# A change to a kernel

A Trainium2 kernel in raw Bass. Each change is traced through the code before it is run; then its result is given, and at the end why.

## The inputs

From the reference program:

~~~python
D_MODEL = 1024
BATCH = 1
SEQ = 256
DEPTH = 2
EPS = 1e-6
D_FF = 2816
CONV_WIDTH = 4
D_RG = D_MODEL // 2
RG_BLOCKS = 8
RG_C = 8.0
ML_HEADS = 4
D_ML = D_MODEL // 2
ML_HEAD_DIM = D_ML // ML_HEADS
ML_CHUNK = 128
D_AB_IN = 2 * D_RG + 4 * D_ML + 2 * ML_HEADS
NSA_HEADS = 16
NSA_GROUPS = 4
NSA_HEAD_DIM = 64
NSA_KV = NSA_GROUPS * NSA_HEAD_DIM
NSA_WIDTH = NSA_HEADS * NSA_HEAD_DIM
CMP_BLOCK = 32
CMP_STRIDE = 16
CMP_HIDDEN = 256
SEL_BLOCK = 64
SEL_TOPN = 8
WINDOW = 256
NSA_QBLOCK = 64
NSA_BRANCHES = 3
D_NSA_IN = NSA_WIDTH + 6 * NSA_KV + NSA_BRANCHES * NSA_HEADS
FORCED_SCORE = 1e6
N_EVEN = (DEPTH + 1) // 2
N_ODD = DEPTH // 2
PLE_DIM = 256
Q_BLOCK = 128
MLA_HEADS = 8
MLA_Q_LORA = 384
MLA_KV_LORA = 256
MLA_NOPE = 64
MLA_ROPE = 32
MLA_V = 64
MLA_QK = MLA_NOPE + MLA_ROPE
ROPE_THETA = 10000.0
GDN_HEADS = 4
GDN_DK = 128
GDN_DV = 128
GDN_CONV = 4
GDN_CHUNK = 64
GDN_KW = GDN_HEADS * GDN_DK
GDN_VW = GDN_HEADS * GDN_DV
GDN_CONV_CH = 2 * GDN_KW + GDN_VW
def setup_inputs(seed=0):
    out = dict(first_inputs(seed))
    for name, value in second_inputs(seed + 1).items():
        if name != "x":
            out[name + "_2"] = value
    return out
def setup_inputs(seed=0):
    import zlib
    import numpy as np
    out = dict(_drawn_inputs(seed))
    spreads = {}
    factors = {'rg_b_r': 8.0,
     'rg_b_i': 8.0,
     'ml_conv_b': 3.748,
     'ml_b_i': 200.0,
     'nsa_pe_k': 5.193,
     'nsa_k_b1': 8.0,
     'nsa_v_b1': 5.232,
     'nsa_b_gate': 2.873,
     'ln_ffn1_2': 3.174,
     'mla_q_a_norm_2': 8.0,
     'mla_kv_a_norm_2': 6.59,
     'mla_q_norm_2': 8.0,
     'mla_k_norm_2': 8.0,
     'gdn_out_norm_2': 10.957,
     'dsa_q_norm_2': 99.048,
     'dsa_k_norm_2': 31.201,
     'dsa_kidx_norm_2': 49.915,
     'ln_ffn2_2': 3.887,
     'ln_ple_2': 161.804}
    for name, (base, spread) in spreads.items():
        noise = np.random.default_rng([zlib.crc32(name.encode()), seed]).standard_normal(out[name].shape)
        drawn = base * np.exp(spread * noise) if base else spread * noise
        out[name] = jnp.asarray(drawn.astype(out[name].dtype))
    for name, factor in factors.items():
        out[name] = (out[name] * factor).astype(out[name].dtype)
    return out
~~~

## The kernel

This version passes the check below. Parts that the changes do not touch are left out, as marked.

~~~python
import numpy as np
import concourse.bass as bass
from concourse import mybir
from collections import namedtuple
from contextlib import ExitStack
F32 = mybir.dt.float32
I32 = mybir.dt.int32
R32 = mybir.dt.float32r
ALU = mybir.AluOpType
ACT = mybir.ActivationFunctionType
AX = mybir.AxisListType
MUL, ADD, SUB, MAX, MIN = ALU.mult, ALU.add, ALU.subtract, ALU.max, ALU.min
# ... lines 13 to 16 left out
NW = 20000
BIG = -1e30
EPS = 1e-6
# ... lines 20 to 25 stand in the diff
    cross = lambda t: [(f"{t}{n}.{half}", 2048, True) for half in range(2) for n in range(2)]
    plain = lambda t, n: [(t, n, False)]
    p = ffn("f1.0")
    p += two("ab_x") + plain("ab_if", 64) + two("ab_q", "ab_k", "ab_v", "ab_g", "ab_o") + cross("ab_w")
# ... lines 30 to 42 left out
VEC = [("ffn1_norm", 16), ("mix_norm", 16), ("ffn2_norm", 16), ("rg_conv_w", 16), ("rg_conv_b", 4), ("rg_b_r", 4),
# ... lines 44 to 69 left out
    def wait_ge(self, *names):
        for name in names if self.e is not None else ():
            sem, val = self.b.at[name]
            if self.met.get(sem, 0) < val:
                self.met[sem] = val
                self.e.wait_ge(self.b.sem[sem], val)
# ... lines 76 to 80 left out
    def done(self, inst, inc, sem=None, by=1):
# ... lines 82 to 89 left out
class Vec(Lane):
    pool = False
    def tt(self, out, a, b, op, inc=None, back=1):
        self.hold(back)
        self.done(self.e and self.e.tensor_tensor(out, a, b, op), inc)
    def ts(self, out, a, s1, s2, op0, op1, inc=None, back=1):
# ... lines 96 to 100 left out
    def stt(self, out, a, s, b, op0, op1, inc=None, back=1):
        self.hold(back)
        self.done(self.e and self.e.scalar_tensor_tensor(out, a, s, b, op0, op1), inc)
    def cp(self, out, a, inc=None, back=1):
        self.hold(back)
        self.done(self.e and self.e.tensor_copy(out, a), inc)
    def rec(self, out, a, inc=None, back=1):
        self.hold(back)
        self.done(self.e and self.e.reciprocal(out, a), inc)
    def red(self, out, a, op, inc=None, back=1, negate=False):
        self.hold(back)
        self.done(self.e and self.e.tensor_reduce(out, a, AX.X, op, negate=negate), inc)
    def scan(self, out, a, b, init, op0, op1, inc=None, back=1):
        self.hold(back)
        self.done(self.e and self.e.tensor_tensor_scan(out, a, b, init, op0, op1), inc)
    def sumsq(self, junk, a, acc, inc=None, back=1):
        self.hold(back)
        self.done(self.e and self.e.tensor_tensor_reduce(out=junk, in0=a, in1=a, scale=1.0, scalar=0.0, op0=MUL, op1=ADD,
                                                         accum_out=acc), inc)
    def least(self, out, a, b, scale, acc, inc=None, back=1):
        self.hold(back)
        self.done(self.e and self.e.tensor_tensor_reduce(out=out, in0=a, in1=b, scale=scale, scalar=3e38, op0=ADD, op1=MIN,
                                                         accum_out=acc), inc)
    def set(self, out, v, inc=None, back=1):
        self.hold(back)
        self.done(self.e and self.e.memset(out, v), inc)
    def max8(self, out, a, inc=None, back=1):
        self.hold(back)
        self.done(self.e and self.e.max(out, a), inc)
    def strike(self, out, m, a, v, inc=None, back=1):
# ... lines 131 to 134 left out
    def rsqrt1(self, y, x, t, inc=None):
        self.tt(t, y, y, MUL)
        self.stt(t, t, 0.5, x, MUL, MUL)
        self.stt(y, t, 1.5, y, SUB, MUL, inc=inc)
    def rsqrt2(self, y, x, t, inc=None):
# ... lines 140 to 142 left out
        self.stt(y, t, 5.0, y, ADD, MUL, inc=inc)
    def rsqrt(self, y, x, t, inc=None):
# ... lines 145 to 147 left out
    def dma(self, dst, src, sem, inc=None):
        self.done(self.e and self.e.dma_start(dst, src), inc, sem, 16)
class Scal(Lane):
    def act(self, out, a, f, inc=None, back=1, **kw):
        self.hold(back)
        self.done(self.e and self.e.activation(out, a, f, **kw), inc)
    def dma(self, dst, src, sem, inc=None):
        self.done(self.e and self.e.dma_start(dst, src), inc, sem, 16)
class Mats(Lane):
    def mm(self, out, l, r, start, stop, inc=None):
        inst = self.e and self.e.matmul(out, l, r, start=start, stop=stop)
        if inc is not None:
            self.done(inst, inc)
    def tr(self, out, a, ident, inc=None):
# ... lines 162 to 164 left out
    def mm3(self, out, lh, ll, rh, rl, start, stop, inc=None):
        self.mm(out, lh, rh, start, False)
        self.mm(out, lh, rl, False, False)
        self.mm(out, ll, rh, False, stop, inc)
class Banks:
    def __init__(self, aps):
        self.aps, self.where = aps, {}
        self.fresh()
    def fresh(self):
        self.q, self.ends, self.before = list(range(len(self.aps))), [()] * len(self.aps), {}
# ... lines 175 to 177 left out
        self.before[use] = self.ends[k]
        return use
    def free(self, use):
        return self.before[use]
# ... lines 182 to 187 left out
Stage = namedtuple("Stage", "pe act dve pool")
def build(nc, wts, vecs, rows4, rowb, cons, rgw, xin, out):
    ctx = ExitStack()
    with ctx:
        sb = lambda n, s, dt=F32: ctx.enter_context(nc.sbuf_tensor(n, s, dt))
        VO, NV = offsets(VEC)
        RO, NR = offsets(ROW)
        CO, NC = offsets(CHIP)
# ... lines 196 to 201 left out
        vt, rt, ct = sb("vt", [128, NV]), sb("rt", [128, NR]), sb("ct", [128, NC])
        r4, r0 = sb("r4", [4, 4]), sb("r0", [4, 128])
        small = sb("small", [128, 1024])
        work = sb("work", [128, NW])
        ps = Banks([ctx.enter_context(nc.psum_tensor(f"ps{i}", [128, 512], F32))[:, :] for i in range(8)])
        book = Book()
        def v3(ap, a):
            return ap.rearrange("p (a b) -> p a b", a=a)
# ... lines 210 to 215 left out
        X = v3(Xt[:, :], 2)
        XB = v3(XBt[:, :], 8)
        XH, XL = XB[:, :, 0:256], XB[:, :, 256:512]
        XF = v3(work[:, 0:2048], 8)
        vec = lambda n, a=0, b=None: vt[:, VO[n][0] + a:VO[n][0] + (VO[n][1] if b is None else b)]
        row = lambda n: rt[:, RO[n][0]:RO[n][0] + RO[n][1]]
        con = lambda n: ct[:, CO[n][0]:CO[n][0] + CO[n][1]]
        hs = lambda h: slice(h * 128, h * 128 + 128)
# ... lines 224 to 236 left out
        WHOLE = [name for name, _, two in PL if two]
        OWN = ("fin_g", "nsa_gt", "nsa_w2", "pl_p_0", "pl_p_1")
# ... lines 239 to 244 stand in the diff
        ONCE = ("nsa_c0", "nsa_c1")
# ... lines 246 to 252 stand in the diff
            return WHOLE[q] if q < len(WHOLE) else None
        def gone(name, part):
            if part == 0 and f"{name}:a" in book.at:
# ... lines 256 to 262 left out
        def wide(name):
            o = POS[name] % 2 * SLOT
            return WH[:, o:o + COLS[name]], WL[:, o:o + COLS[name]]
# ... lines 266 to 287 left out
        def flipped(t, kt):
            return f"{t}.xl{kt // 2}" if kt % 2 else f"{t}.xl{kt // 2}.0"
        def on_pool(name, part):
            return part == 1 and COLS[name] == 2048 and name not in BUSY
        def hi(A, name, which=None):
            for part in (parts(name) if which is None else which) if name else ():
                if part in parts(name) and f"{name}:hi{part}" not in A.mine:
                    wh, _, w = cut(name, part)
                    A.wait_ge(loaded(name, part))
                    if POS[name] >= 2:
                        before = ahead(name, -2)
                        A.wait_ge(gone(before, min(part, parts(before)[-1])))
                    A.act(wh, w, ACT.Copy, inc=f"{name}:hi{part}")
        def lo(E, name, which=None):
            for part in (parts(name) if which is None else which) if name else ():
                if part in parts(name) and f"{name}:lo{part}" not in E.mine and on_pool(name, part) == E.pool:
                    wh, wl, w = cut(name, part)
                    E.wait_ge(f"{name}:hi{part}")
                    E.tt(wl, w, wh.bitcast(F32), SUB, inc=f"{name}:lo{part}")
        def hi_dve(V, name, part):
            wh, _, w = cut(name, part)
            V.wait_ge(loaded(name, part), gone(ahead(name, -2), part))
            V.cp(wh, w, inc=f"{name}:hi{part}")
        def cm_pe(P, piece, t, head=None, between=None):
# ... lines 312 to 314 left out
            for kts in (range(2), range(2, 4), range(4, 8)) if head else (range(8),):
                for u in range(2):
                    P.wait_ge(f"{piece}:lo{u}")
                    for kt in kts:
                        P.wait_ge(flipped(t, kt))
                        ws = slice(u * 1024 + kt * 128, u * 1024 + kt * 128 + 128)
# ... lines 321 to 327 left out
        def tms_pe(P, pieces, nk, n, t, between=None, head=None, halves=False):
# ... lines 329 to 333 left out
            for c, piece in enumerate(pieces):
                wh, wl = wide(piece)
                for js in (range(2), range(2, nk)) if head and c == 0 else (range(nk),):
                    for i in range(2):
                        P.wait_ge(*ps.free(f"{last}/{i}"))
                        if halves and i:
                            P.wait_ge(f"{piece}:lo0", f"{piece}:lo1", *ps.free(f"{last}/b"))
                            for e in range(2):
                                for j in js:
                                    kt, ws = c * nk + j, slice(j * n + e * 256, j * n + e * 256 + 256)
# ... lines 344 to 346 left out
                        for j in js:
                            kt = c * nk + j
                            for part in range((j * n + n - 1) // 1024 + 1):
                                P.wait_ge(f"{piece}:lo{part}")
                            P.wait_ge(flipped(t, kt))
# ... lines 352 to 373 left out
        def in_dve(V, t, q, src, back=1):
# ... lines 375 to 383 left out
        def out_pe(P, t, half, n, i):
# ... lines 385 to 389 left out
            for j in range(4):
                kt, ws = 4 * half + j, slice(j * 512, j * 512 + 512)
# ... lines 392 to 415 left out
        n_ss, n_x, n_r, n_h, n_t, n_q, n_s4, n_s5, n_f = sm(2), sm(2), sm(2), sm(2), sm(2), sm(2), sm(4), sm(4), sm(2)
        DG, RB = work[:, NW - 512:NW - 256], work[:, NW - 256:NW]
        follow = {}
# ... lines 419 to 431 left out
        def flip_act(A, t, g, half, amid=None):
            for q in (2 * half, 2 * half + 1):
                if amid and q % 2:
                    amid(A)
                A.wait_ge(f"{t}.tr{q}")
                for u in range(2):
                    kt = 2 * q + u
                    A.act(XH[:, kt, :], ps[f"{t}.tr{q}"][:, u * 256:u * 256 + 256], ACT.Copy, scale=g[:, kt:kt + 1],
                          inc=f"{t}.xh{q}" if u else None, back=2 if kt else 1)
# ... lines 441 to 446 left out
        def flip_pool(G, t):
            for q in range(4):
                sl = slice(2 * q, 2 * q + 2)
                G.wait_ge(f"{t}.xl{q}")
                G.tt(XF[:, sl, :], XH[:, sl, :].bitcast(F32), XL[:, sl, :].bitcast(F32), ADD, inc=f"{t}.xf" if q == 3 else None,
                     back=2 if q else 1)
        def unscaled(t, g, prev, rows, whole=False):
# ... lines 454 to 460 stand in the diff
                          accum_out=n_s4[:, 2 * half + i:2 * half + i + 1], inc=(f"{t}.sq" if half else f"{t}.sqa") if i else None)
# ... lines 462 to 473 stand in the diff
                    flip_dve(V, t, g, q)
                if q in (4, 5):
                    V.wait_ge(f"{t}.sq")
                    V.tt(n_ss, n_s4[:, 0:2], n_s4[:, 2:4], ADD)
                    V.ts(n_x, n_ss, ROOT / 1024, ROOT * EPS, MUL, ADD)
                    V.rsqrt0(n_r, n_x)
                if q in (4, 6):
                    V.rsqrt1(n_r, n_x, n_t)
                    V.rsqrt2(n_r, n_x, n_t, inc=f"{t}.nr")
                    for i in range(2) if rows else ():
                        V.ts(DG[:, hs(i)], IDN, n_r[:, i:i + 1], None, MUL, None, inc=f"{t}.dg" if i else None, back=1 + i)
            follow[prev] = Stage(pe, act, dve, (lambda G: flip_pool(G, t)) if whole else None)
            return follow[prev]
# ... lines 487 to 513 stand in the diff
                    V.wait_ge(f"{t}.sq2")
                    V.tt(n_ss, n_s5[:, 0:2], n_s5[:, 2:4], ADD)
                    V.ts(n_ss, n_ss, ROOT / 1024, None, MUL, None)
                    V.stt(n_ss, n_x, EPS, n_ss, MUL, ADD)
                    V.rsqrt(n_r, n_ss, n_t, inc=f"{t}.nr")
                    for i in range(2):
# ... lines 520 to 526 stand in the diff
            P.wait_ge(f"{t}.dg", *ps.free(bank))
            P.mm(ps[bank][:, 0:256], ONES, DG, True, True, inc=f"{t}.rb")
            if use is None:
                ps.give(bank, f"{t}.rbe")
        def row_dve(V, t, use=None):
            V.wait_ge(f"{t}.rb")
            V.cp(RB, ps[use or f"{t}.rb"][:, 0:256], inc=f"{t}.rbe")
        def softplus_dve(V, t, step, dst, x, t1, t2, t3, inc=None):
# ... lines 535 to 557 left out
        tA, tB, tC, nl, gfin = sm(4), sm(4), sm(4), sm(4), sm(8)
        keep = fill["small"]
        def params_dve(V, j):
            if j == 5:
                V.wait_ge("vt", "rt", "r4", "ct1", "par.nl")
# ... lines 563 to 573 left out
            if j == 9:
                V.wait_ge("par.nea")
                V.ts(nea[0:4, :], nea[0:4, :], -1.0, None, MUL, None)
                V.ts(dnb[0:4, 0:4], IDN[0:4, 0:4], r4[0:4, 3:4], None, MUL, None)
                V.ts(dnb[0:4, 4:8], IDN[0:4, 0:4], nea[0:4, :], None, MUL, None)
# ... lines 579 to 591 stand in the diff
            SG, H, GU, LW = v3(buf(512), 2), v3(buf(512), 2), v3(buf(1024), 2), v3(buf(1024), 2)
            HH, HL = v3(HHt[:, :], 3), v3(HLt[:, :], 3)
            first = t == "f1.0"
            after = prev in ("ab", "nsa", "ev", "pl0", "od")
            last = f"{t}.{NFF - 1}"
            def down(P, j, n, i):
                piece = f"{t}.{j}"
                wh, wl = wide(piece)
                P.wait_ge(f"{t}.hl{j}", f"{piece}:lo2", *ps.free(f"{t}.acc{i}{n}"), f"{t}.rbe")
                ws = slice(2048 + n * 512, 2560 + n * 512)
                P.mm3(ps[f"{t}.acc{i}{n}"], HH[:, j % 2, hs(i)], HL[:, j % 2, hs(i)], wh[:, ws], wl[:, ws], j == 0, False,
                      inc=f"{piece}:d" if n and i else f"{piece}:d0" if i and j == NFF - 3 else None)
            def down_last(P, n):
# ... lines 605 to 615 stand in the diff
                A.wait_ge(loaded(last, 2), f"{t}.{NFF - 3}:d{'' if n else '0'}")
                A.act(wh[:, s], w[:, s], ACT.Copy, inc=f"{last}:hi2{'' if n else 'a'}")
            def split_last_dve(V, n):
                wh, wl, w = cut(last, 2)
                s = slice(n * 512, n * 512 + 512)
                V.wait_ge(f"{last}:hi2{'' if n else 'a'}")
                V.tt(wl[:, s], w[:, s], wh[:, s].bitcast(F32), SUB, inc=f"{last}:lo2{'' if n else 'a'}")
            def product(P, j, u, kts):
                piece, use = f"{t}.{j}", f"{t}.{'gu'[u]}{j}"
                wh, wl = wide(piece)
                for kt in kts:
                    P.wait_ge(flipped(t, kt))
                    ws = slice(u * 1024 + kt * 128, u * 1024 + kt * 128 + 128)
# ... lines 629 to 639 left out
            def start_act(A):
                wh, _, w = start_cut()
# ... lines 642 to 644 left out
            def start_quarter_act(A):
                wh, _, w = start_cut()
                A.wait_ge(f"{t}.0:lda")
                A.act(wh[:, :, 0:256], w[:, :, 0:256], ACT.Copy, inc=f"{t}.0:hia")
            def start_pe(P):
                wh, wl = wide(f"{t}.0")
                banks = [ps[f"{t}.{'gu'[u]}0"][:, 0:256] for u in range(2)]
                part = lambda w, u, kt: w[:, u * 1024 + kt * 128:u * 1024 + kt * 128 + 128]
                P.wait_ge(f"{t}.xh0", f"{t}.0:hia", *ps.free(f"{t}.g0"), *ps.free(f"{t}.u0"))
                for u in range(2):
                    for kt in range(2):
                        P.mm(banks[u], part(wh, u, kt), XH[:, kt, :], kt == 0, False)
                P.wait_ge(flipped(t, 1))
                for u in range(2):
                    for kt in range(2):
                        P.mm(banks[u], part(wh, u, kt), XL[:, kt, :], False, False)
                P.wait_ge(f"{t}.0:loa")
# ... lines 662 to 667 stand in the diff
                V.wait_ge(f"{t}.0:hi{key}")
                V.tt(wl[:, us, s], w[:, us, s], wh[:, us, s].bitcast(F32), SUB, inc=f"{t}.0:lo{key}")
# ... lines 670 to 687 stand in the diff
                                product(P, j, u, kts)
                        if j == 0 and kts[0] == 0:
                            norm.pe(P, 1)
# ... lines 691 to 707 left out
                if t in follow:
                    follow[t].pe(P, 0)
                down(P, NFF - 2, 1, 1)
                down_last(P, 1)
                for i in range(2):
# ... lines 713 to 719 stand in the diff
                hi(A, f"{t}.1", (1,) if after else (0, 1))
                for j in range(NFF):
# ... lines 722 to 740 left out
                    else:
                        split_last_act(A, 0)
                        for i in range(2):
                            A.wait_ge(f"{t}.h{j}{i}")
                            A.act(HH[:, 2, hs(i)], H[:, b, hs(i)], ACT.Copy, inc=f"{t}.hh{j}{i}")
                        split_last_act(A, 1)
                        hi(A, nx2, (1,))
                    if first:
# ... lines 749 to 757 stand in the diff
                    for u in range(2):
# ... lines 759 to 761 left out
                for q in range(2 if first else 1, 4):
                    norm.dve(V, q)
                    if after and q == 1:
                        hi_dve(V, f"{t}.1", 0)
# ... lines 766 to 771 stand in the diff
                    norm.dve(V, 5)
                    lo(V, f"{t}.1", (0, 1))
                    norm.dve(V, 6)
                for j in range(NFF):
# ... lines 776 to 791 left out
                    if j < NFF - 1:
# ... lines 793 to 801 left out
                        V.wait_ge(f"{t}.hh{j}")
# ... lines 803 to 817 left out
                for i in range(2):
                    V.wait_ge(f"{t}.hh{j}{i}")
                    V.tt(HL[:, 2, hs(i)], H[:, b, hs(i)], HH[:, 2, hs(i)].bitcast(F32), SUB, inc=f"{t}.hl{j}{i}")
                split_last_dve(V, 1)
                for n in range(2):
                    for i in range(2):
                        xv = X[:, i, n * 512:n * 512 + 512]
                        V.wait_ge(f"{last}:d" if n and i else f"{t}.fin{i}{n}")
                        V.stt(xv, ps[f"{t}.acc{i}{n}"], n_q[:, i:i + 1], xv, MUL, ADD, inc=f"{t}.x{i}{n}", back=2 if i else 1)
                    if n == 0 and t in follow:
                        follow[t].dve(V, 0)
            def pool(G):
# ... lines 830 to 835 stand in the diff
            A.wait_ge(piece, *free)
# ... lines 837 to 940 left out
        def out_quarter(P, t, q, n, i):
# ... lines 942 to 947 left out
            for j in (q % 2 * 2, q % 2 * 2 + 1):
                kt, ws = q // 2 * 4 + j, slice(j * 512, j * 512 + 512)
# ... lines 950 to 959 left out
        def ab_mixer(prev):
# ... lines 961 to 979 left out
            NC, COL = sm(8), sm(16)
# ... lines 981 to 989 left out
            YH, YL = v3(HHt[:, 0:512], 2), v3(HLt[:, 0:512], 2)
# ... lines 991 to 1076 left out
            def output_gate_pe(P, q):
# ... lines 1078 to 1081 left out
                for i in range(2):
                    for kt in range(8):
                        P.wait_ge(flipped(t, kt))
# ... lines 1085 to 1095 left out
            def first_pe(P, n, i):
                piece, use = f"{t}_w{n}.0", f"{t}.w{n}{i}"
                ps.take(use)
                wh, wl = wide(piece)
# ... lines 1100 to 1106 stand in the diff
                for j in js:
                    ws = slice(j * 512, j * 512 + 512)
# ... lines 1109 to 1159 left out
            def silu_of(A, piece):
                D = place[piece[:-2]][1]
# ... lines 1162 to 1179 left out
            def output_gate_act(A, q):
                for i in range(2):
                    A.wait_ge(f"ab_o.{q}" if i else f"ab_o.{q}:i0")
                    A.act(OO[:, i, q * 256:q * 256 + 256], ps[f"ab_o.{q}"][:, i * 256:i * 256 + 256], ACT.Sigmoid, scale=n_r[:, i:i + 1],
                          inc=f"ab_o.{q}.e" if i else None, back=1 + i)
            def turned_act(A, i):
                A.wait_ge(f"ab.ht{i}")
                for h in range(4):
                    A.act(XH[:, 4 + h, hs(i)], ps[f"ab.ht{i}"][:, hs(h)], ACT.Copy, scale=vec("ml_norm")[:, h:h + 1],
                          inc=f"ab.yhb{i}" if h == 3 else None, back=4 if h else 1)
            def act(A):
# ... lines 1191 to 1193 left out
                A.wait_ge("ab_if:ld")
# ... lines 1195 to 1264 left out
                in_act(A, t, 1, Y8, "ab.ya1", "ab_o.1")
                hi(A, ahead("ab_o.1"), (0,))
# ... lines 1267 to 1276 stand in the diff
                V.tt(dst, v3(ps[piece], 2), over(RB, 2, 256), MUL, inc=f"{piece}.e")
# ... lines 1278 to 1280 left out
            def taps_dve(V, piece):
                XP, D, w, _, m, o = place[piece[:-2]]
# ... lines 1283 to 1289 left out
            def back_lo_dve(V, i):
                V.wait_ge(f"ab.yhb{i}")
                for h in range(4):
                    V.stt(XL[:, 4 + h, hs(i)], ps[f"ab.ht{i}"][:, hs(h)], vec("ml_norm")[:, h:h + 1], XH[:, 4 + h, hs(i)].bitcast(F32), MUL, SUB,
                          inc=f"ab.ylb{i}" if h == 3 else None, back=4 if h else 1)
            def dve(V):
# ... lines 1296 to 1331 left out
                V.wait_ge("ab.r4")
# ... lines 1333 to 1398 left out
                V.wait_ge("ab_o.0.e", "ab_o.1.e")
                for c in range(2):
                    for h in range(4):
# ... lines 1402 to 1412 stand in the diff
                        V.wait_ge(f"{t}_w{n}.1" + ("" if i else ":i0"))
# ... lines 1414 to 1418 left out
            def pool(G):
                G.wait_ge("ab.z")
                for n in range(2):
# ... lines 1422 to 1427 stand in the diff
            norm = unscaled(t, vec("mix_norm", 8, 16), prev, True, whole=True)
            fill["work"] = 2048
# ... lines 1430 to 1442 left out
            OT = v3(buf(2048), 8)
# ... lines 1444 to 1460 left out
            def scores_pe(P, n):
# ... lines 1462 to 1464 left out
                P.wait_ge("nsa_k0.0.e", "nsa_k1.0.e", *ps.free(f"nsa.s{n}0"), *ps.free(f"nsa.s{n}1"))
# ... lines 1466 to 1480 left out
            def result_pe(P, n):
                m, b = n // 2, n % 2
                a, bank = m // 4, f"nsa.O{m}"
                if not b:
                    ps.take(bank)
                    P.wait_ge("nsa.pct1", "nsa.vc.e1", "nsa_v.1.e0", "nsa_v.1.e1", *ps.free(bank))
# ... lines 1487 to 1495 left out
            def way_pe(P, q, n, i):
# ... lines 1497 to 1503 left out
                for j in (q % 2 * 2, q % 2 * 2 + 1):
                    kt, ws = hf * 4 + j, slice(j * 512, j * 512 + 512)
# ... lines 1506 to 1509 left out
            def heads_pe(P):
                for n in range(NP + 3):
# ... lines 1512 to 1517 left out
                    if n == 0:
                        values_pe(P, 0, 1)
                        ps.take("nsa.ct")
                        P.wait_ge("nsa.pc0", "nsa.pc1", *ps.free("nsa.ct"))
# ... lines 1522 to 1544 left out
            def heads_act(A):
                for n in range(NP + 3):
# ... lines 1547 to 1566 left out
                    if n == 0:
                        A.wait_ge("nsa.ct")
                        A.act(PCT[0:120, :, :], v3(ps["nsa.ct"][0:120, :], 2), ACT.Copy, inc="nsa.pct1")
                    if n < 2:
                        A.wait_ge("nsa_v.1" if n else "nsa_v.1:i0")
# ... lines 1572 to 1631 left out
            def compress_pe(P, r):
# ... lines 1633 to 1636 left out
                P.wait_ge(f"nsa_vw1.{r}:ld")
# ... lines 1638 to 1693 left out
            def act(A):
                norm.act(A)
                for piece in ("nsa_c0", "nsa_c1", "nsa_q0.0", "nsa_q0.1"):
                    hi(A, ahead(piece))
                for i in range(2):
                    A.wait_ge(f"nsa_gt{i}.e")
                    A.act(GT[:, i, :], GT[:, i, :], ACT.Tanh, scale=0.5, inc=f"nsa.gt{i}")
                A.wait_ge("nsa_kw1.3")
                A.act(HT, ps["nsa.hh"][:, 0:256], ACT.Copy, inc="nsa.hh.e")
                hi(A, ahead("nsa_q1.0"))
                hi(A, ahead("nsa_q1.1"))
                A.wait_ge("nsa.g1")
                A.act(T1, T1, ACT.Tanh, scale=GELU, inc="nsa.g2")
                hi(A, ahead("nsa_k0.0"))
                for i in range(2):
                    A.wait_ge(f"nsa.cm{i}")
                    A.act(PC[:, i, :], PC[:, i, :], ACT.Exp, inc=f"nsa.ce{i}")
                hi(A, ahead("nsa_k1.0"))
                hi(A, ahead("nsa_v.0"))
                heads_act(A)
                in_act(A, t, 3, OT, "nsa.ot7")
                last_act(A, t)
# ... lines 1716 to 1814 left out
            def pool(G):
                norm.pool(G)
                G.wait_ge(f"{t}.dg")
                for piece in ("nsa_c0", "nsa_c1", "nsa_q0.0", "nsa_q0.1", "nsa_q1.0", "nsa_q1.1"):
                    lo(G, ahead(piece))
            return Stage(pe, act, dve, pool)
        def even_mixer(prev):
# ... lines 1822 to 1832 left out
            OY = v3(OYf, 8)
# ... lines 1834 to 1841 left out
            XP, XG = v3(at(16384, 1040), 4), v3(at(10496, 520), 2)
# ... lines 1843 to 1904 left out
            def sums_pe(P, n):
                D = KSQ if n else QSQ
# ... lines 1907 to 1952 left out
            def turn4_pe(P, n, i):
                D = (K3, V3)[n]
# ... lines 1955 to 2151 left out
            def silu_of(A, piece):
                D, _ = place[piece[:-2]]
# ... lines 2154 to 2389 left out
            def back_lo_dve(V, i):
                V.wait_ge(f"ev.yhb{i}")
                V.tt(XL[:, 4:8, hs(i)], OY[:, 4:8, hs(i)], XH[:, 4:8, hs(i)].bitcast(F32), SUB, inc=f"ev.ylb{i}")
# ... lines 2393 to 2563 left out
        def odd_mixer(prev):
# ... lines 2565 to 2571 left out
            OT = v3(buf(2048), 8)
# ... lines 2573 to 2632 left out
            def between(P, piece):
                if piece == "od_q0.0":
                    sums_pe(P, "od.ks", "od_kv.0")
                    ps.give("od.ks", "od.ks.e")
                if piece == "od_q1.0":
                    sums_pe(P, "od.qs", "od_q0.0")
                    key_scale_pe(P)
                if piece == "od_q1.1":
                    sums_pe(P, "od.qs", "od_q0.1", False)
                    sums_pe(P, "od.qs", "od_q1.0", False)
                    ps.give("od.qs", "od.qs.e")
# ... lines 2644 to 2706 left out
            def act(A):
                A.wait_ge("od_kx:ld")
# ... lines 2709 to 2830 left out
        def ple(t, li, prev):
            norm = unscaled(t, vec("ln_ple_2", li * 8, li * 8 + 8), prev, False)
# ... lines 2833 to 2836 left out
            def input_pe(P, n, i):
# ... lines 2838 to 2840 left out
                P.wait_ge("pl_p_0:ld", "pl_i_0:ld", *ps.free(use))
# ... lines 2842 to 2858 left out
            def act(A):
                norm.act(A)
                for n in range(2):
                    hi(A, ahead(gate(n)[0]))
                    if n == 0:
                        hi(A, ahead(gate(n)[1]))
                    for i in range(2):
                        last = gate(n)[1]
                        A.wait_ge(f"{last}:b" if li and n and i else last if i else f"{last}:i0", f"{t}.nh")
                        if li and n and i:
                            for c in range(2):
                                s = slice(c * 256, c * 256 + 256)
                                A.wait_ge(last if c else f"{last}:b")
                                A.act(TH[:, n, i, s], ps[f"{last}/{'b' if c else i}"][:, 0:256], ACT.Tanh, scale=n_h[:, i:i + 1],
                                      inc=f"{last}.e{i}" if c else f"{last}.eb", back=1 + c)
                            continue
                        A.act(TH[:, n, i, :], ps[f"{last}/{i}"], ACT.Tanh, scale=n_h[:, i:i + 1], inc=f"{last}.e{i}")
# ... lines 2876 to 2906 left out
            def pool(G):
                lo(G, ahead(gate(0)[0]))
                lo(G, ahead(gate(0)[1]))
# ... lines 2910 to 2913 left out
        stages = [fresh(ffn, "f1.0", vec("ffn1_norm", 0, 8), "in"), fresh(ab_mixer, "f1.0"),
# ... lines 2915 to 2919 left out
                  fresh(odd_mixer, "g1.1"), fresh(ffn, "g2.1", vec("ln_ffn2_2", 8, 16), "od"), fresh(ple, "pl1", 1, "g2.1")]
        plain = {"ab_if": "ab_if:lo", "ev_ab": "ev_ab:lo",
                 "ev_qup": "ev_qup", "ev_kvup": "ev_kvup", "pl_i_0": "pl_i_0"}
# ... lines 2923 to 2929 stand in the diff
            x_in(0)
            at = 0
            front, rear = [()] * NSLOT, [()] * NSLOT
            for name, n, two in PL:
                src = wts[at:at + 128 * n].rearrange("(p n) -> p n", p=128)
                at += 128 * n
                if name in ("nsa_gt", "nsa_w2"):
                    S.wait_ge("f1.1.2:d")
                    S.dma(NG if name == "nsa_gt" else W2, src, name, inc=f"{name}:ld")
                    continue
                if name == "fin_g":
                    S.wait_ge("f2.1.2:d")
                    S.dma(FG, src, "gain", inc="fin_g:ld")
                    continue
                if name in ("pl_p_0", "pl_p_1"):
                    S.wait_ge("g1.1.2:d" if name == "pl_p_1" else "g2.0.2:d")
# ... lines 2946 to 2952 left out
                S.wait_ge(*front[r])
# ... lines 2954 to 2965 left out
                elif two:
                    S.dma(raw(name)[:, 0:2048], src[:, 0:2048], f"slot{r}", inc=f"{name}:ld0")
                    S.wait_ge(*rear[r])
                    S.dma(raw(name)[:, 2048:n], src[:, 2048:n], f"rear{r}", inc=f"{name}:ld")
                else:
                    S.wait_ge(*rear[r])
                    S.dma(raw(name), src, f"slot{r}", inc=f"{name}:ld")
                front[r] = [f"{name}:lo{part}" for part in parts(name) if part < 2 or name == "ev_kv"] if two else [plain.get(name, name)]
                if name == "od_kx":
# ... lines 2975 to 2980 stand in the diff
                if 8 <= k <= 11:
# ... lines 2982 to 2990 left out
            for n in range(2):
                for i in range(2):
                    if n and i:
                        for c in range(2):
                            s = slice(512 + c * 256, 768 + c * 256)
                            S.wait_ge("pl1.x11" if c else "pl1.xb")
# ... lines 2997 to 2999 left out
                    S.wait_ge(f"pl1.x{i}{n}")
                    S.dma(o3[:, i, s], X[:, i, s], f"outs{i}{n}", inc=f"out{i}{n}")
# ... lines 3002 to 3030 stand in the diff
        def lane(cls, eng, sem, pool=False):
# ... lines 3032 to 3038 left out
        for name in book.names:
            book.sem[name] = ctx.enter_context(nc.semaphore(name))
# ... lines 3041 to 3043 left out
        def _(eng):
            sync(lane(Scal, eng, "sync_done"))
        @block.tensor
        def _(eng):
            tensor(lane(Mats, eng, "matmul_done"))
        @block.scalar
        def _(eng):
            scalar(lane(Scal, eng, "scalar_done"))
        @block.vector
        def _(eng):
            vector(lane(Vec, eng, "vector_done"))
        @block.gpsimd
        def _(eng):
            gpsimd(lane(Vec, eng, "pool_done", True))
def _layout(inp):
    D = 1024
# ... lines 3060 to 3094 left out
    o["nsa_q0"], o["nsa_q1"] = [tiles(wq[:, 0:512])], [tiles(wq[:, 512:1024])]
# ... lines 3096 to 3107 left out
    o["ev_gq"], o["ev_gk"], o["ev_gv"] = [tiles(w[:, 672:1184])], [tiles(w[:, 1184:1696])], [tiles(w[:, 1696:2208])]
    o["ev_z"], o["ev_ab"] = [tiles(w[:, 2208:2720])], [flat(kp(w[:, 2720:2728]))]
# ... lines 3110 to 3119 left out
    for name, n, _ in PL:
# ... lines 3121 to 3175 left out
    aps = {}
    for name, a in arrays.items():
        a = arrays[name] = np.ascontiguousarray(a)
        aps[name] = nc.dram_tensor(name, a.shape, F32, kind="ExternalInput").ap()
# ... lines 3180 to 3184 left out
~~~

## The check

Each version is built for the chip and then run in the instruction-level simulator with its race detector on. The run must end, and the outputs must be finite and agree with the reference within bounds. A version can fail by a data race, a semaphore race, a deadlock, NaN or inf, wrong values, a read of memory that it has not written, or a refusal by the build. The simulator fills memory that was never written with NaN and refuses most reads of bytes that still belong to an earlier tile.

## Change 1, to the kernel above

~~~diff
--- before.py
+++ after.py
@@ -20,6 +20,7 @@
 ROOT = 64.0 / 9
 GELU = 0.7978845608028654
 WARM = 4
+STILL = 3
 def plan():
     ffn = lambda t: [(f"{t}.{j}", 3072, True) for j in range(NFF)]
     two = lambda *t: [(f"{x}.{i}", 2048, True) for x in t for i in range(2)]
@@ -239,6 +240,7 @@
         AT = {name: k for k, name in enumerate(name for name, _, _ in PL if name not in OWN and name[:7] != "nsa_vw1")}
         AT.update({f"nsa_vw1.{r}": AT[f"nsa_kw1.{r}"] for r in range(4)})
         FG = work[:, 0:1024]
+        GX = v3(work[:, 8192:10240], 2)
         NG, W2 = work[:, 18432:18816], work[:, 18816:19072]
         PI = work[:, 0:2048].rearrange("p (n i d) -> p n i d", n=2, i=2)
         PP = v3(work[:, 18816:19328], 2)
@@ -246,7 +248,7 @@
         COLS = {name: n // 2 if name in ONCE else n for name, n, _ in PL}
         POS = {name: q for q, name in enumerate(WHOLE)}
         BUSY = ("ab_q.0", "ab_q.1", "ab_k.0", "ab_k.1", "ab_v.0", "ab_v.1", "ab_g.0", "ab_g.1", "ab_o.0", "ab_o.1", "ab_w0.0",
-                "ab_w1.0", "ab_w0.1", "ab_w1.1", "nsa_q0.0", "nsa_k0.0", "nsa_k1.0", "nsa_v.0", "nsa_v.1", "nsa_w0.0", "nsa_w1.0", "nsa_w0.1", "nsa_w1.1", "ev_gk.1", "ev_gq.0", "ev_gq.1", "ev_gv.0", "ev_gv.1", "ev_z.0", "ev_z.1", "ev_w0.0", "ev_w1.0", "ev_w0.1",
+                "ab_w0.1", "ab_w1.1", "nsa_q0.0", "nsa_k0.0", "nsa_k1.0", "nsa_v.0", "nsa_v.1", "nsa_w0.0", "nsa_w1.0", "nsa_w0.1", "nsa_w1.1", "ev_gk.1", "ev_gq.0", "ev_gq.1", "ev_gv.0", "ev_gv.1", "ev_z.0", "ev_z.1", "ev_w0.0", "ev_w1.0", "ev_w0.1",
                 "ev_w1.1", "pl_g1_0.0", "pl_g1_0.1", "pl_g1_1.0", "pl_g1_1.1", "od_ix.1", "od_kv.0", "od_kv.1", "od_q0.0", "od_q0.1", "od_q1.0", "od_q1.1", "od_w0.0", "od_w1.0", "od_w0.1", "od_w1.1")
         def ahead(name, n=2):
             q = POS[name] + n
@@ -454,7 +456,7 @@
             SQ4 = work[:, 2048:4096].rearrange("p (n i d) -> p n i d", n=2, i=2)
             def pe(P, half):
                 flip_pe(P, t, X, half, lambda i, half: f"{prev}.x{i}{half}")
-            def act(A, between=None, early=None, amid=None):
+            def act(A, early=None, amid=None, between=None):
                 def square(half, i):
                     A.wait_ge(f"{prev}.x{i}{half}")
                     A.act(SQ4[:, half, i, :], X[:, i, half * 512:half * 512 + 512], ACT.Square,
@@ -462,12 +464,16 @@
                 flip_act(A, t, g, 0, amid)
                 if early:
                     early(A)
+                if between:
+                    flip_act(A, t, g, 1)
+                    between(A, 0)
                 square(0, 0)
                 square(0, 1)
                 if between:
-                    between(A)
+                    between(A, 1)
                 square(1, 0)
-                flip_act(A, t, g, 1)
+                if not between:
+                    flip_act(A, t, g, 1)
                 square(1, 1)
             def dve(V, q):
                 if q < 4:
@@ -487,27 +493,27 @@
         def unscaled2(t, g, prev):
             norm = unscaled(t, g, prev, True)
             SQ4 = work[:, 2048:4096].rearrange("p (n i d) -> p n i d", n=2, i=2)
-            quarter = lambda n, i: X[:, i, n * 512:n * 512 + 512]
+            quarter = lambda D, n, i: D[:, i, n * 512:n * 512 + 512]
             def act(A):
                 norm.act(A)
                 for n in range(2):
                     for i in range(2):
                         A.wait_ge(f"{t}.gx{i}{n}")
-                        A.act(SQ4[:, n, i, :], quarter(n, i), ACT.Square, accum_out=n_s5[:, 2 * n + i:2 * n + i + 1],
+                        A.act(SQ4[:, n, i, :], quarter(GX, n, i), ACT.Square, accum_out=n_s5[:, 2 * n + i:2 * n + i + 1],
                               inc=f"{t}.sq2" if n and i else None)
-            def with_first(V, n):
-                V.wait_ge(f"{t}.sq" if n else f"{t}.sqa", "fin_g:ld")
-                for i in range(2):
-                    V.tt(quarter(n, i), quarter(n, i), FG[:, n * 512:n * 512 + 512], MUL, inc=f"{t}.gx{i}{n}", back=2)
+            def pool(G):
+                G.wait_ge("fin_g:ld")
+                for n in range(2):
+                    for i in range(2):
+                        G.wait_ge(f"{prev}.x{i}{n}")
+                        G.tt(quarter(GX, n, i), quarter(X, n, i), FG[:, n * 512:n * 512 + 512], MUL, inc=f"{t}.gx{i}{n}", back=2)
             def dve(V, q):
                 if q < 4:
                     norm.dve(V, q)
-                if q == 1:
+                if q == 3:
                     lo(V, f"{t}.1", (0,))
-                if q == 3:
-                    with_first(V, 0)
                 if q == 4:
-                    with_first(V, 1)
+                    V.wait_ge(f"{t}.sq")
                     V.tt(n_ss, n_s4[:, 0:2], n_s4[:, 2:4], ADD)
                     V.ts(n_x, n_ss, ROOT / 1024, ROOT * EPS, MUL, ADD)
                     lo(V, f"{t}.1", (1,))
@@ -520,7 +526,7 @@
                         V.ts(DG[:, hs(i)], IDN, n_r[:, i:i + 1], None, MUL, None, inc=f"{t}.dg" if i else None, back=1 + i)
                 if q == 5:
                     V.rsqrt(n_f, n_x, n_t, inc=f"{t}.nf")
-            follow[prev] = Stage(norm.pe, act, dve, None)
+            follow[prev] = Stage(norm.pe, act, dve, pool)
             return follow[prev]
         def row_pe(P, t, use=None):
             bank = use or ps.take(f"{t}.rb")
@@ -579,13 +585,17 @@
                 for k in range(2):
                     V.ts(dib[0:4, 4 * k:4 * k + 4], IDN[0:4, 0:4], r4[0:4, k:k + 1], None, MUL, None)
         def params_act(A, j):
-            if j == 5:
+            if j == 4:
                 A.wait_ge("vt", "rt", "r4", "ct1")
+                A.act(nl, vec("rg_lambda"), ACT.Copy, scale=-1.0, inc="par.nl")
             if 6 <= j <= 8:
                 softplus_act(A, "par", j - 6, tA, tB, tC)
             if j == 8:
                 A.wait_ge("par.c4")
                 A.act(nea[0:4, :], r4[0:4, 2:3], ACT.Exp, inc="par.nea")
+        def cleared_pe(P, n):
+            for _ in range(n):
+                P.mm(ps.aps[7][:, 0:256], work[:, 0:128], work[:, 0:256], True, True)
         def ffn(t, g, prev):
             norm = unscaled2(t, g, prev) if t == "g1.0" else unscaled(t, g, prev, True)
             fill["work"] = 4608
@@ -605,11 +615,14 @@
                 j, piece = NFF - 1, last
                 wh, wl = wide(piece)
                 ws = slice(2048 + n * 512, 2560 + n * 512)
-                P.wait_ge(f"{piece}:lo2{'' if n else 'a'}")
-                for i in range(2):
+                for i in range(2):
+                    o = ps[f"{t}.acc{i}{n}"]
+                    P.wait_ge(f"{piece}:hi2{'' if n else 'a'}", f"{t}.hh{j}{i}")
+                    P.mm(o, HH[:, 2, hs(i)], wh[:, ws], False, False)
+                    P.wait_ge(f"{piece}:lo2{'' if n else 'a'}")
+                    P.mm(o, HH[:, 2, hs(i)], wl[:, ws], False, False)
                     P.wait_ge(f"{t}.hl{j}{i}")
-                    P.mm3(ps[f"{t}.acc{i}{n}"], HH[:, 2, hs(i)], HL[:, 2, hs(i)], wh[:, ws], wl[:, ws], False, True,
-                          inc=f"{piece}:d" if n and i else f"{t}.fin{i}{n}")
+                    P.mm(o, HL[:, 2, hs(i)], wh[:, ws], False, True, inc=f"{piece}:d" if n and i else f"{t}.fin{i}{n}")
             def split_last_act(A, n):
                 wh, _, w = cut(last, 2)
                 s = slice(n * 512, n * 512 + 512)
@@ -662,6 +675,23 @@
                 for u in range(2):
                     for kt in range(2):
                         P.mm(banks[u], part(wl, u, kt), XH[:, kt, :], False, False)
+            def joint_pe(P):
+                wh, wl = wide(f"{t}.0")
+                banks = [ps[f"{t}.{'gu'[u]}0"][:, 0:256] for u in range(2)]
+                part = lambda w, u, kt: w[:, u * 1024 + kt * 128:u * 1024 + kt * 128 + 128]
+                P.wait_ge(f"{t}.xh0")
+                for u in range(2):
+                    P.wait_ge(f"{t}.0:hi{u}", *ps.free(f"{t}.{'gu'[u]}0"))
+                    for kt in range(2):
+                        P.mm(banks[u], part(wh, u, kt), XH[:, kt, :], kt == 0, False)
+                for u in range(2):
+                    P.wait_ge(f"{t}.0:lo{u}")
+                    for kt in range(2):
+                        P.mm(banks[u], part(wl, u, kt), XH[:, kt, :], False, False)
+                for kt in range(2):
+                    P.wait_ge(flipped(t, kt))
+                    for u in range(2):
+                        P.mm(banks[u], part(wh, u, kt), XL[:, kt, :], False, False)
             def start_dve(V, u=None):
                 wh, wl, w = start_cut()
                 us, s, key = (slice(0, 2), slice(0, 256), "a") if u is None else (u, slice(256, 1024), u)
@@ -670,18 +700,21 @@
             def pe(P):
                 if first:
                     norm.pe(P, 0)
+                    cleared_pe(P, STILL)
                 for j in range(NFF):
                     for u in range(2):
                         ps.take(f"{t}.{'gu'[u]}{j}")
                     for kts in (range(2), range(2, 4), range(4, 6), range(6, 8)) if j == 0 else (range(8),):
-                        opening = first and j == 0 and kts[0] == 0
+                        opening = j == 0 and kts[0] == 0
                         if opening:
-                            start_pe(P)
+                            (start_pe if first else joint_pe)(P)
                         for u in () if opening else range(2):
                             P.wait_ge(f"{t}.{j}:lo{u}", *ps.free(f"{t}.{'gu'[u]}{j}"))
                             if j == 1 and u == 1:
                                 c = 4 if t == "g1.0" else 2
                                 product(P, j, u, range(c))
+                                if first:
+                                    P.wait_ge("ones:ld")
                                 row_pe(P, t, f"{t}.acc11")
                                 product(P, j, u, range(c, 8))
                             else:
@@ -713,7 +746,7 @@
                     ps.give(f"{t}.acc{i}1", f"{t}.x{i}1")
             def act(A):
                 if first:
-                    norm.act(A, early=start_act, amid=start_quarter_act)
+                    norm.act(A, early=start_act, amid=start_quarter_act, between=lambda A, part: hi(A, f"{t}.1", (part,)))
                 else:
                     hi(A, f"{t}.0", (0, 1))
                     norm.act(A)
@@ -749,9 +782,10 @@
                         params_act(A, j)
                     if t == "g1.0" and j in (6, 7):
                         A.wait_ge(f"{t}.nf")
-                        A.act(X[:, j - 6, :], X[:, j - 6, :], ACT.Copy, scale=n_f[:, j - 6:j - 5], inc=f"{t}.xf{j}")
+                        A.act(X[:, j - 6, :], GX[:, j - 6, :], ACT.Copy, scale=n_f[:, j - 6:j - 5], inc=f"{t}.xf{j}")
             def dve(V):
                 if first:
+                    V.wait_ge("vt0")
                     norm.dve(V, 0)
                     start_dve(V)
                     norm.dve(V, 1)
@@ -766,6 +800,9 @@
                 if t == "g1.0":
                     norm.dve(V, 4)
                 elif after:
+                    lo(V, f"{t}.1", (0, 1))
+                    norm.dve(V, 4)
+                elif first:
                     lo(V, f"{t}.1", (0, 1))
                     norm.dve(V, 4)
                 else:
@@ -830,6 +867,8 @@
                 G.wait_ge(f"{last}:lo2")
                 lo(G, ahead(last, 1), (0, 1))
                 lo(G, ahead(last))
+                if t == "f2.1":
+                    follow[t].pool(G)
             return Stage(pe, act, dve, pool)
         def conv_act(A, piece, XP, D, wcol, bcol, *free):
             q, b3 = int(piece[-1]), v3(ps[piece], 2)
@@ -1100,7 +1139,8 @@
                 P.wait_ge(f"{piece}:lo0", f"{t}.yl0", *ps.free(use))
                 for kt in range(2):
                     ws = slice(kt * 512, kt * 512 + 512)
-                    P.mm3(ps[use], YH[:, kt, hs(i)], YL[:, kt, hs(i)], wh[:, ws], wl[:, ws], kt == 0, False)
+                    P.mm3(ps[use], YH[:, kt, hs(i)], YL[:, kt, hs(i)], wh[:, ws], wl[:, ws], kt == 0, False,
+                          inc=f"{piece}:a" if i and kt else None)
             def back_pe(P, n, i, js=range(4)):
                 piece, use = f"{t}_w{n}.1", f"{t}.w{n}{i}"
                 wh, wl = wide(piece)
@@ -1267,10 +1307,12 @@
                 for q in range(2):
                     output_gate_act(A, q)
                 hi(A, ahead("ab_o.1"), (1,))
-                for i in range(2):
-                    hi(A, ahead("ab_w0.0"), (i,))
-                    turned_act(A, i)
-                hi(A, ahead("ab_w1.0"))
+                hi(A, ahead("ab_w0.0"), (0,))
+                turned_act(A, 0)
+                hi(A, ahead("ab_w0.0"), (1,))
+                hi(A, ahead("ab_w1.0"), (0,))
+                turned_act(A, 1)
+                hi(A, ahead("ab_w1.0"), (1,))
                 last_act(A, t)
             def rows_dve(V, piece, dst):
                 V.wait_ge(piece)
@@ -1402,11 +1444,12 @@
                         j = 4 * c + h
                         V.stt(HT[:, hs(j)], TOT[:, j, 0:128], y4[:, j:j + 1], OO[:, c, hs(h)], MUL, MUL, inc=f"ab.hn{c}" if h == 3 else None,
                               back=8 if j else 1)
-                lo(V, ahead("ab_o.1"), (1,))
-                for i in range(2):
-                    lo(V, ahead("ab_w0.0"), (i,))
-                    back_lo_dve(V, i)
-                lo(V, ahead("ab_w1.0"))
+                lo(V, ahead("ab_w0.0"), (0,))
+                back_lo_dve(V, 0)
+                lo(V, ahead("ab_w0.0"), (1,))
+                lo(V, ahead("ab_w1.0"), (0,))
+                back_lo_dve(V, 1)
+                lo(V, ahead("ab_w1.0"), (1,))
                 for i in range(2):
                     for n in range(2):
                         xv = X[:, i, n * 512:n * 512 + 512]
@@ -1422,6 +1465,7 @@
                     for e in range(2):
                         G.dma(BD[64 * e:64 * e + 64, n, :, 64 * e:64 * e + 64],
                               rgw[n].rearrange("(t e) c d -> e c t d", e=2)[e], f"bd{n}{e}", inc=f"ab.bd{n}{e}")
+                lo(G, ahead("ab_o.1"))
             return Stage(pe, act, dve, pool)
         def nsa_mixer(prev):
             t = "nsa"
@@ -2923,7 +2967,7 @@
         offset, cols = offsets(CON)
         lev, tail = offset["lev"][0], offset["cm01"][0]
         def sync(S):
-            S.dma(ct[:, 0:256], cons[:, 0:256], "cons0", inc="ct0")
+            S.dma(ct[:, 0:128], cons[:, 0:128], "cons0", inc="ct0")
             def x_in(n):
                 for i in range(2):
                     S.dma(X[:, i, n * 512:n * 512 + 512], xin[i * 128:i * 128 + 128, n * 512:n * 512 + 512], f"x{i}{n}", inc=f"in.x{i}{n}")
@@ -2975,6 +3019,11 @@
                     front[r].append("od_wi")
                 if COLS[name] > 2048:
                     rear[r] = [f"{name}:lo2"] if two else front[r]
+                if k == 2:
+                    S.dma(vt[:, 16:NV], vecs[:, 16:NV], "vecs", inc="vt")
+                    S.dma(rt[:, :], rowb, "rowb", inc="rt")
+                    S.dma(r4[:, :], rows4, "rows4", inc="r4")
+                    S.dma(ct[:, 128:256], cons[:, 128:256], "ones", inc="ones:ld")
                 if k == 3:
                     S.dma(ct[:, 256:lev], cons[:, 256:lev], "cons1")
                     S.dma(ct[:, tail - 384:CO["bd2"][0]], cons[:, tail:cols], "cons1", inc="ct1")
@@ -3002,29 +3051,27 @@
             S.wait_ge("out00", "out10", "out01", "out110", "out111")
         def tensor(P):
             P.wait_ge("warm")
-            for _ in range(WARM):
-                P.mm(ps.aps[7][:, 0:256], work[:, 0:128], work[:, 0:256], True, True)
-            P.wait_ge("ct0", "vt")
+            cleared_pe(P, WARM)
+            P.wait_ge("ct0")
             for k, s in enumerate(stages):
                 if k == 1:
-                    P.wait_ge("ct1", "rt", "r4")
+                    P.wait_ge("ct1", "vt", "rt", "r4")
                 if s.pe:
                     s.pe(P)
         def scalar(A):
-            A.dma(vt[:, :], vecs, "vecs", inc="vt")
-            A.dma(rt[:, :], rowb, "rowb", inc="rt")
-            A.dma(r4[:, :], rows4, "rows4", inc="r4")
-            A.wait_ge("ct0", "vt")
-            A.act(nl, vec("rg_lambda"), ACT.Copy, scale=-1.0, inc="par.nl")
+            A.dma(vt[:, 0:16], vecs[:, 0:16], "vecs0", inc="vt0")
+            A.wait_ge("warm")
+            A.act(nl, work[:, 0:4], ACT.Copy)
+            A.wait_ge("vt0")
             for s in stages:
                 s.act(A)
         def vector(V):
             V.set(work[:, 0:256], 0.0, inc="warm")
-            V.wait_ge("ct0", "vt")
+            V.wait_ge("ct0")
             for s in stages:
                 s.dve(V)
         def gpsimd(G):
-            G.wait_ge("ct1", "rt", "r4")
+            G.wait_ge("ct1", "vt", "rt", "r4")
             for s in stages:
                 if s.pool:
                     s.pool(G)
~~~

### Trace

1. The hunks, in order.
- `STILL = 3`. `GX` names work[:, 8192:10240] as [128,2,1024]. `BUSY` loses ab_w1.0.
- `unscaled.act`: parameters reordered; with `between`, the second flip moves ahead of the squares.
- `unscaled2`: the gain product moves from Vector in place on X to GpSimd into GX.
- `params_act`: nl is written at j == 4. `cleared_pe` writes bank 7.
- `down_last`: mm3 is split with finer waits. `joint_pe` opens g0/u0 for later ffns.
- `pe`: filler matmuls, the opening choice and a wait on `ones:ld`. `act`/`dve`: f1.0.1 split earlier.
- Copy at j 6, 7 reads GX. f2.1's pool calls `follow[t].pool(G)`.
- ab: a `:a` increment, reordered splits, ab_w1.0 part 1 on GpSimd.
- Loads of ct, vt, rt, r4 are split and moved; the waits at the head of each lane change.

2. Start-up loads. Does anything read vt[:, 16:], rt, r4 or ct[:, 128:256] before it lands?
- VEC begins with `("ffn1_norm", 16)`, so `vec("ffn1_norm", 0, 8)` is vt[:, 0:8], inside `vt[:, 0:16]`, loaded under vt0. ScalarE waits `A.wait_ge("vt0")` before the stages, and Vector `V.wait_ge("vt0")` before `norm.dve(V, 0)`.
- rg_lambda is read in `params_act` at j == 4, after `A.wait_ge("vt", "rt", "r4", "ct1")`. Vector's `params_dve` at j == 5 keeps its wait on all four and `par.nl`. PE waits at k == 1, GpSimd at its head.
- ct[:, 128:256] must be ONES and ct[:, 0:128] IDN; the CHIP order is left out. On the printed lines, `row_pe` is the user of ONES in f1.0, and `P.wait_ge("ones:ld")` stands before it at j 1, u 1. Later PE uses follow it in program order.

3. Could that new wait hang? Sync issues vt, rt, r4 and ones at k == 2 and ct1 at k == 3. Sync's waits there can at most ask for `lo` of earlier f1.0 pieces, whose splits need only their own loads and, for pieces from the third on, PE's `gone` of the piece two back. For f1.0.0 and f1.0.1 no such wait exists (`POS[name] >= 2`). So ones lands without needing `row_pe`.

4. The nl warm-up: `A.act(nl, work[:, 0:4], ACT.Copy)` comes after `A.wait_ge("warm")`, and Vector's memset covers work[:, 0:256]. The later nl write is on the same engine behind `hold`; Vector reads after `par.nl`. Closed.

5. The filler: three matmuls read work[:, 0:256] and write bank 7, columns 0:256, after `norm.pe(P, 0)`. f1.0's squares use work 2048:4096 and its buffers begin at 4608, so the zeros stay. Half 0 of the flip uses two banks, tr0 and tr1. If `take` hands out `list(range(8))` from the front, these are 0 and 1; its body is left out. Per the Trainium skill's PSUM page a start matmul clears bits only in its own bank, so tr0 and tr1 keep theirs. PE matmuls complete in order, so a later owner of bank 7 overwrites cleanly.

6. ScalarE's new order in f1.0: flip 0 with the quarter split, `start_act`, flip 1 (tr2, tr3), hi0 of f1.0.1, squares (0,0) and (0,1), hi1, square (1,0), square (1,1). Is tr2 reachable? PE issues `norm.pe(P, 1)` right after `start_pe`, which needs xh0, hia, loa and the xl of kt 0, 1. ScalarE has finished its part before tr2; Vector's `start_dve` and `norm.dve` 0, 1 precede its loop. No cycle. Vector then takes `lo(V, f"{t}.1", (0, 1))`, which waits hi1; ScalarE does not wait on Vector in between. The later `hi(A, ...)` repeats are stopped by the `A.mine` test.

7. The parameter swap: a caller giving `between` by position would now hit `early(A)`, also a one-argument call. The printed callers pass only `A` by position. The ab, ev and od calls are left out.

8. `joint_pe` on a later ffn: g0 and u0 are two takes, hence two banks, each started at kt 0. Products hi·hi, lo·hi, hi·lo for kt 0, 1 equal the old mm3 sum. Waits: xh0, hi{u}, free, lo{u}, `flipped` 0 and 1. All those names existed, since `lo` itself waits hi. The `product` call is skipped only for the opening pair, so nothing is added twice; kts 2 to 7 follow as before.

9. `down_last`: i 0, n 0: wait hi2a and hh210 (NFF is 22, j is 21), HH·wh; wait lo2a, HH·wl; wait hl210, HL·wh with the increment. The three terms match mm3. `split_last_act` increments hi2a after its write, and ScalarE's order (split 0, hh, split 1) gives each name. No wait asks for something behind PE's own later work.

10. GX. Who else uses work 8192:10240? ffn buffers run from 4608 by 512+512+1024+1024 to 7680, SQ4 ends at 4096, FG is 0:1024, DG and RB sit at the top. The nsa mixer's accesses lie before f2.1's x increments, which GpSimd awaits per quarter: `G.wait_ge(f"{prev}.x{i}{n}")`. fin_g is awaited first. GpSimd reads SBUF only, which is legal.
- ScalarE awaits gx{i}{n} for each square, so the Copy `X <- GX * n_f` at j 6, 7 follows every GpSimd read of X. PE's transposes are covered by the tr waits in `flip_act`, and the squares of X are ScalarE's own, behind `hold`.
- The values equal the former in-place product. ev, after g1.0, shows XP at 16384 and XG at 10496, both above 10240.

11. Does moving gx to GpSimd close a cycle? At the end of f2.1's pool GpSimd waits lo2 (Vector, before the x updates), then x and fin_g, which sync issues after `f2.1.2:d`. None needs g1.0's gx. Vector at q 3 waits g1.0.1's hi0, which ScalarE issues ahead of its gx waits; gx is now independent of Vector's q 3. The dropped waits sqa and fin_g guarded only the removed writes, and `V.wait_ge(f"{t}.sq")` is put back at q 4.

12. ab. `ahead("ab_o.1")` is ab_w1.0, `ahead("ab_w0.0")` ab_w0.1, `ahead("ab_w1.0")` ab_w1.1. Outside BUSY with 2048 columns, part 1 of ab_w1.0 passes `on_pool`, and `lo(G, ahead("ab_o.1"))` supplies lo1 after ScalarE's hi1. Vector's call for part 1 is gone; part 0 stays Vector's, its call unprinted.

13. `:a` makes `gone(name, 0)` return early. `first_pe` reads kt 0, 1, columns 0:1024, exactly part 0; the increment is on i 1, kt 1, after i 0 in PE order if called i 0 then i 1. So ab_w0.1's hi0 overwrites only consumed columns. ScalarE now asks for ab_w1.0:a before `turned_act(A, 1)`. That would hang only if PE needed yhb1 before `first_pe(P, 1, 1)`. The weight order w0.0, w1.0, w0.1, w1.1 on two alternating slots puts the first halves first; the `pe` body is left out.

14. Weighing: no printed line shows a fault. The riskiest new access is GX with the rewrite of X, closed by `A.wait_ge(f"{t}.gx{i}{n}")` ahead of the Copy. Next are the unprinted PE order in ab and the CHIP order. The forecast is that the version passes.

Verdict before the run: it passes the check (chance of passing: 81 in 100).

### Result

The version passed the check. It also gave the right result on a Trainium2 chip.

## Why change 1 passed

A near version deadlocked:

~~~text
DeadlockException: Deadlock detected!
simulate(): machine quiescent with 5 timeline(s) still parked — deadlock:
  Core 0: DVE waits for PE, PE waits for SP, SP waits for DVE.
  Core 0: DVE is stuck at I-19196 (EventSemaphore, just before kernel.py:107): matmul_done (Sem128) is 7 and must be >= 8. PE I-978 (Matmult, kernel.py:159) would add 1, but comes 1 instruction after I-977, where PE is stuck; 1050 more instructions would add to it.
  Core 0: PE is stuck at I-977 (EventSemaphore, just before kernel.py:159): cons1 (Sem116) is 16 and must be >= 48. SP I-73 (DMACopy, kernel.py:156) would add 16, but comes 1 instruction after I-72, where SP is stuck; 1 more instruction would add to it.
[cut]
~~~

From that version to this one:

~~~diff
--- before.py
+++ after.py
@@ -715,5 +715,5 @@
                                 product(P, j, u, range(c))
                                 if first:
-                                    P.wait_ge("ct1")
+                                    P.wait_ge("ones:ld")
                                 row_pe(P, t, f"{t}.acc11")
                                 product(P, j, u, range(c, 8))
@@ -3024,5 +3024,5 @@
                     S.dma(rt[:, :], rowb, "rowb", inc="rt")
                     S.dma(r4[:, :], rows4, "rows4", inc="r4")
-                    S.dma(ct[:, 128:256], cons[:, 128:256], "cons1")
+                    S.dma(ct[:, 128:256], cons[:, 128:256], "ones", inc="ones:ld")
                 if k == 3:
                     S.dma(ct[:, 256:lev], cons[:, 256:lev], "cons1")
~~~

The easiest place to break is the new wait on ONES inside f1.0. `ct[:, 128:256]` no longer comes with ct0, and PE needs it in `row_pe` at j 1, u 1, well before the k == 1 wait for ct1. The line that keeps it right is `S.dma(ct[:, 128:256], cons[:, 128:256], "ones", inc="ones:ld")` at k == 2, with `P.wait_ge("ones:ld")`: own semaphore, own value.

In the near version the same load counted on `cons1` and PE waited for `ct1`, which takes all three loads: 16 + 2 × 16 = 48. The message shows `cons1` at 16. So the k == 2 load had landed with PE parked, and the two k == 3 loads had not been issued: I-73 stands behind I-72, where SP waits for DVE. DVE waits for the eighth `matmul_done`, from I-978, the `Matmult` next after PE's stuck wait. That is likely `row_pe`'s `inc=f"{t}.rb"`, with DVE likely in `row_dve`. The DVE signal that SP needs is cut from the message; it is likely a `lo` of an earlier f1.0 piece, queued behind `row_dve`.

The rule, from message and code: a wait must not require loads that the queue issues only after work behind that wait.

The trace in hindsight. The forecast was right. Step 3 decided it: ones is issued at k == 2 on a semaphore of its own, so PE's wait needs nothing behind `row_pe`. The near run supports this, since that load had landed while PE was parked.

Step 3 is false where it says of sync's waits up to k == 3 that they ask for `lo` pieces "whose splits need only their own loads and, for pieces from the third on, PE's `gone`". In the near run SP, ahead of its k == 3 loads, waits for a DVE parked on PE's next matmul, so that wait also needs the matmul behind PE's stuck wait, likely the row product. The step therefore missed that the case is saved only because PE's wait counts the k == 2 load alone: the near version had the same placement and deadlocked.

Steps 2, 5, 7, 12 and 13 rested partly on left-out lines; the pass settles their doubts for the simulator.

To carry over. When a constant's load is split so that an early reader waits for one part, check that the awaited value counts only loads that the queue issues before any of its own waits depends on work behind that reader. An awaited value that also counts later loads, as that of `ct1` on `cons1` did, breaks this.
